# A change to a kernel

A Trainium2 kernel in Tile. Each change is traced through the code before it is run; then its result is given, and at the end why.

## The inputs

From the reference program:

~~~python
D_MODEL = 2048
BATCH = 1
SEQ = 256
DEPTH = 1
HEAD_DIM = 128
MLA_HEADS = D_MODEL // (2 * HEAD_DIM)
MOBA_HEADS = D_MODEL // (2 * HEAD_DIM)
MLA_NOPE = 128
MLA_ROPE = 64
MLA_V = 128
KV_RANK = 512
MOBA_BLOCK = 256
MOBA_TOPK = 3
Q_CHUNK = 128
MOBA_Q_CHUNK = 64
PLE_DIM = 256
ROPE_THETA = 10000.0
EPS = 1e-6
NEG = -1e30
D_FF = -(-8 * D_MODEL // (3 * 256)) * 256
MLA_Q_COLS = MLA_HEADS * (MLA_NOPE + MLA_ROPE)
MOBA_W = MOBA_HEADS * HEAD_DIM
MLA_OUT = MLA_HEADS * MLA_V
MIX_WIDTH = MLA_OUT + MOBA_W
IN_COLS = MLA_Q_COLS + KV_RANK + MLA_ROPE + 3 * MOBA_W
kernel_name = "hybrid_mla_moba_parallel_heads"
_drawn_inputs = setup_inputs
def setup_inputs(seed: int = 0) -> dict:
    key = jax.random.key(seed)
    ks = jax.random.split(key, 20)
    f32 = jnp.float32
    def w(k, shape, fan_in):
        return jax.random.normal(k, shape, f32) * (fan_in ** -0.5)
    def gain(k, shape):
        return 1.0 + 0.02 * jax.random.normal(k, shape, f32)
    x = jax.random.normal(ks[0], (BATCH, SEQ, D_MODEL), f32)
    p = jax.random.normal(ks[1], (DEPTH, BATCH, SEQ, PLE_DIM), f32)
    positions = jnp.broadcast_to(jnp.arange(SEQ, dtype=jnp.int32)[None, :], (BATCH, SEQ))
    return {
        "x": x,
        "p": p,
        "positions": positions,
        "attn_norm": gain(ks[2], (DEPTH, D_MODEL)),
        "w_in": w(ks[3], (DEPTH, D_MODEL, IN_COLS), D_MODEL),
        "kv_norm": gain(ks[4], (DEPTH, KV_RANK)),
        "w_ukv": w(ks[5], (DEPTH, KV_RANK, MLA_HEADS * (MLA_NOPE + MLA_V)), KV_RANK),
        "w_o": w(ks[6], (DEPTH, MIX_WIDTH, D_MODEL), MIX_WIDTH),
        "ffn_norm": gain(ks[7], (DEPTH, D_MODEL)),
        "w_gate": w(ks[8], (DEPTH, D_MODEL, D_FF), D_MODEL),
        "w_up": w(ks[9], (DEPTH, D_MODEL, D_FF), D_MODEL),
        "w_down": w(ks[10], (DEPTH, D_FF, D_MODEL), D_FF),
        "ple_norm": gain(ks[11], (DEPTH, D_MODEL)),
        "w_ple_gate": w(ks[12], (DEPTH, D_MODEL, D_MODEL), D_MODEL),
        "w_ple_proj": w(ks[13], (DEPTH, PLE_DIM, D_MODEL), PLE_DIM),
        "final_norm": gain(ks[14], (D_MODEL,)),
    }
def setup_inputs(seed=0):
    import zlib
    import numpy as np
    out = dict(_drawn_inputs(seed))
    spreads = {}
    factors = {'attn_norm': 8.0, 'kv_norm': 8.0, 'ffn_norm': 4.21, 'ple_norm': 8.0, 'final_norm': 2.786}
    for name, (base, spread) in spreads.items():
        noise = np.random.default_rng([zlib.crc32(name.encode()), seed]).standard_normal(out[name].shape)
        drawn = base * np.exp(spread * noise) if base else spread * noise
        out[name] = __import__('jax').numpy.asarray(drawn.astype(out[name].dtype))
    for name, factor in factors.items():
        out[name] = (out[name] * factor).astype(out[name].dtype)
    return out
~~~

## The kernel

This version passes the check below.

~~~python
from contextlib import ExitStack
import concourse.bass as bass
import concourse.tile as tile
from concourse import mybir
from concourse._compat import with_exitstack
F32 = mybir.dt.float32
F32R = mybir.dt.float32r
BF = mybir.dt.bfloat16
I32 = mybir.dt.int32
AF = mybir.ActivationFunctionType
ALU = mybir.AluOpType
AX = mybir.AxisListType
PSUM = bass.MemoryType.PSUM
SEQ, D = 256, 2048
NT = SEQ // 128
KD = D // 128
HM, HB = 8, 8
NOPE, ROPE, DH = 128, 64, 128
RANK, PLE, DFF = 512, 256, 5632
C_KV = HM * (NOPE + ROPE)
C_PE = C_KV + RANK
C_QB = C_PE + ROPE
C_KB = C_QB + HB * DH
C_VB = C_KB + HB * DH
EPS = 1e-6
NEG = -1e30
MAGIC = 12582912.0
TWO_PI = 6.283185307179586
@with_exitstack
def kernel_body(ctx, tc, x, p, positions, attn_norm, w_in, kv_norm, w_ukv, w_o, ffn_norm,
                             w_gate, w_up, w_down, ple_norm, w_ple_gate, w_ple_proj, final_norm,
                             inv_freq, out):
    nc = tc.nc
    ctx.enter_context(tc.manual_schedule())
    const = ctx.enter_context(tc.tile_pool(name="const", bufs=1))
    wpool = ctx.enter_context(tc.tile_pool(name="wpool", bufs=3))
    big = ctx.enter_context(tc.tile_pool(name="big", bufs=1))
    work = ctx.enter_context(tc.tile_pool(name="work", bufs=2))
    small = ctx.enter_context(tc.tile_pool(name="small", bufs=2))
    psum = ctx.enter_context(tc.tile_pool(name="psum", bufs=1, space=PSUM))
    bank = [psum.tile([128, 512], F32, name=f"bank{i}") for i in range(8)]
    B = {"acc": bank[0:4], "rot": bank[4:8], "next": 0}
    def obank():
        b = B["rot"][B["next"] % len(B["rot"])]
        B["next"] += 1
        return b
    def swap_banks():
        n, rot = B["next"] % len(B["rot"]), B["rot"]
        B["acc"], B["rot"], B["next"] = rot[n:] + rot[:n], B["acc"], 0
    aT = [big.tile([128, KD, SEQ], F32R, name=f"aT{i}") for i in range(2)]
    xt = big.tile([128, NT, D], F32, name="x", tag="xh")
    x_v = x.rearrange("b (t q) d -> q (b t) d", q=128)
    def load_x(dst, c0, c1):
        nc.sync.dma_start(dst[:, :, c0:c1], x_v[:, :, c0:c1])
    jp = const.tile([128, 128], I32, name="jp")
    nc.gpsimd.iota(jp, pattern=[[1, 128]], base=0, channel_multiplier=-1)
    tabs = big.tile([128, 1152], F32, name="tabs", tag="tabs")
    cos, sin = (tabs[:, i:i + 128].rearrange("q (t f) -> q t f", t=NT) for i in (0, 128))
    kpeT, mask, inv, growa, growb = tabs[:, 256:512], tabs[:, 512:896], tabs[:, 896:960], tabs[0:16, 1024:1152], tabs[0:36, 1024:1152]
    nc.sync.dma_start(growa, attn_norm.rearrange("o (k q) -> (o k) q", q=128))
    load_x(xt, 0, 256)
    posi = const.tile([128, NT], I32, name="posi")
    def load_small():
        nc.gpsimd.tensor_copy(inv[:, 0:1], xt[:, 0, 256:257])
        nc.gpsimd.dma_start(inv, bass.AP(tensor=inv_freq.tensor, offset=inv_freq.offset, ap=[[0, 128], [1, 64]]))
        nc.gpsimd.dma_start(posi, positions.rearrange("o (t q) -> q (o t)", q=128))
        for g, r0, n in ((kv_norm, 0, 4), (ffn_norm, 4, 16), (ple_norm, 20, 16)):
            nc.gpsimd.dma_start(growb[r0:r0 + n], g.rearrange("o (k q) -> (o k) q", q=128))
    warm = const.tile([128, 1], F32, name="warm0")
    nc.vector.memset(warm, 0.0)
    nc.scalar.copy(warm, warm)
    ident = const.tile([128, 128], F32, name="ident")
    nc.vector.tensor_scalar(ident, jp, 0.0, None, op0=ALU.is_equal)
    nc.vector.memset(mask[:, 128:256], 0.0)
    nc.vector.tensor_scalar(mask[:, 0:128], jp, 0.0, NEG, op0=ALU.is_gt, op1=ALU.mult)
    nc.vector.tensor_scalar(mask[:, 256:384], jp, 0.0, NEG, op0=ALU.is_gt, op1=ALU.mult)
    gain = const.tile([128, 52], F32, name="gain")
    def gains(rows, c0):
        n = rows.shape[0]
        b = obank()
        nc.tensor.transpose(b[:, 0:n], rows, ident[:n, :n])
        nc.vector.tensor_copy(gain[:, c0:c0 + n], b[:, 0:n])
    zero = work.tile([128, 512], BF, name="junk", tag="junk")
    nc.vector.memset(zero, 0.0)
    def warm_up(n):
        wb = obank()
        for _ in range(n):
            nc.tensor.matmul(wb, zero[:, 0:128], zero, start=True, stop=True)
    warm_up(4)
    gains(growa, 0)
    G_ATT, G_KV, G_FFN, G_PLE = 0, 16, 20, 36
    def split_psum(hi, lo, ps, scale=None):
        if scale is None:
            nc.scalar.copy(hi, ps)
            nc.vector.tensor_tensor(lo, ps, hi.bitcast(F32), op=ALU.subtract)
        else:
            nc.scalar.mul(hi, ps, scale)
            nc.vector.scalar_tensor_tensor(lo, ps, scale, hi.bitcast(F32), op0=ALU.mult, op1=ALU.subtract)
    def act_transpose(src, k0, g0, dst, kd0=None, scaled=False, sums=None):
        kd0 = k0 if kd0 is None else kd0
        part = src[:, :, k0 * 128:k0 * 128 + 256]
        if scaled:
            part = S["nrm"][:, (k0 // 2) % 2]
        b = obank()
        for i in range(2):
            for t in range(NT):
                nc.tensor.transpose(b[:, (2 * i + t) * 128:(2 * i + t + 1) * 128],
                                    part[:, t, i * 128:(i + 1) * 128], ident)
        if sums is None:
            for i in range(2):
                split_psum(dst[0][:, kd0 + i, :], dst[1][:, kd0 + i, :], b[:, i * 256:(i + 1) * 256],
                           gain[:, g0 + k0 + i:g0 + k0 + i + 1])
            return
        whole, some = S["nrm"][:, 2], S["nrm"][:, 3]
        for i in range(2):
            nc.scalar.mul(whole[:, i], b[:, i * 256:(i + 1) * 256], gain[:, g0 + k0 + i:g0 + k0 + i + 1])
        split_psum(dst[0][:, kd0:kd0 + 2, :], dst[1][:, kd0:kd0 + 2, :], whole)
        a11, a21, a12, a22 = (whole[:, i, t * 128:(t + 1) * 128] for i in range(2) for t in range(2))
        some = some.rearrange("q a (b c) -> q (a b) c", b=2)[:, 0:3]
        tt = nc.vector.tensor_tensor
        tt(some[:, 0], a21, a22, op=ALU.add)
        tt(some[:, 1], some[:, 0], a11, op=ALU.subtract)
        tt(some[:, 2], a21, a11, op=ALU.subtract)
        tt(sums[2], a12, some[:, 1], op=ALU.subtract)
        split_psum(sums[0], sums[1], some)
    def square_sum(src, acc):
        junk = work.tile([128, 512], BF, name="junk", tag="junk")
        nc.scalar.activation(junk[:, :src.shape[-1]], src, AF.Square, accum_out=acc)
    def make_rstd(ss, n, name):
        nt = ss.shape[1]
        v = small.tile([128, nt], F32, name="rs_v", tag="rs_v")
        nc.vector.tensor_reduce(v, ss, axis=AX.X, op=ALU.add)
        nc.vector.tensor_scalar(v, v, 1.0 / n, EPS, op0=ALU.mult, op1=ALU.add)
        s = small.tile([128, nt], F32, name="rs_s", tag="rs_s")
        nc.scalar.activation(s, v, AF.Sqrt)
        y = small.tile([128, nt], F32, name="rs_y", tag="rs_y")
        nc.vector.reciprocal(y, s)
        e = small.tile([128, nt], F32, name="rs_e", tag="rs_e")
        nc.vector.tensor_tensor(e, y, y, op=ALU.mult)
        nc.vector.tensor_tensor(e, e, v, op=ALU.mult)
        nc.vector.tensor_scalar(e, e, -0.5, 1.5, op0=ALU.mult, op1=ALU.add)
        r = const.tile([128, nt], F32, name=name)
        nc.vector.tensor_tensor(r, y, e, op=ALU.mult)
        return r
    units = []
    class Unit:
        pass
    def group(name, srcs, ks, chunks, lhs, evac, pool=None, singles=0, per=2, sums=None, sevens=(), adding=(),
              order=None, swap=False, bank0=0, deep=False):
        pairs = [ks[i:i + 1] for i in range(singles)] + [ks[i:i + per] for i in range(singles, len(ks), per)]
        st = {"banks": None, "begun": set()}
        for i, pr in enumerate(pairs):
            u = Unit()
            u.name, u.srcs, u.ks, u.chunks, u.lhs, u.st = name, srcs, pr, chunks, lhs, st
            u.first, u.last, u.evac, u.pool = i == 0, i == len(pairs) - 1, evac, pool
            u.order = order or [(c, t) for c in range(len(chunks)) for t in range(NT)]
            u.idx, u.store, u.again = i, None, None
            u.strassen, u.sevens_first, u.sevens_end = i in sevens, i in sevens[:1], i in sevens[-1:]
            u.mixed, u.sums, u.swap, u.bank0, u.deep, u.adding = len(sevens) > 0, sums, swap, bank0, deep, i in adding
            units.append(u)
    raw = {}
    RING = 12
    raws = [wpool.tile([128, 2048], F32, name=f"raw{i}", tag=f"raw{i}", bufs=1) for i in range(3)]
    ring = [wpool.tile([128, RING * 512], F32R, name=f"ring{p}", tag=f"ring{p}", bufs=1) for p in "hl"]
    more = []
    asking = [-1]
    def load(i):
        if i >= len(units) or units[i].again or i in raw:
            return
        u = units[i]
        u.asked = asking[0]
        n = sum(c1 - c0 for _, c0, c1 in u.srcs)
        nk = len(u.ks)
        if u.raw >= len(raws):
            raws.append(big.tile([128, 2048], F32, name=f"raw{u.raw}", tag=f"f1{'hl'[u.raw - 3]}"))
        r = raws[u.raw][:, 0:nk * n].rearrange("q (k c) -> q k c", k=nk)
        o = 0
        for w, c0, c1 in u.srcs:
            k0 = u.ks[0]
            nc.sync.dma_start(r[:, :, o:o + c1 - c0],
                              w[k0 * 128:(k0 + nk) * 128, c0:c1].rearrange("(k q) c -> q k c", q=128))
            o += c1 - c0
        raw[i] = r
    class Job:
        pass
    jobs, turns = [], []
    def plan(wide):
        last, at = {}, 0
        def job(i, kind, kks, places):
            nonlocal at
            u, jb = units[i], Job()
            jb.unit, jb.kind, jb.kks, jb.turn, jb.first = i, kind, kks, len(turns), None
            if u.store:
                jb.wait = len(turns) - 3
            else:
                top = RING + 4 if u.deep else RING
                while at >= top or (at < RING < at + places) or at + places > top:
                    at = 0 if at + 1 >= top else at + 1
                jb.first = at
                jb.wait = max(last.get(x, -1) for x in range(at, at + places))
                for x in range(at, at + places):
                    last[x] = len(turns)
                at += places
            jobs.append(jb)
            return jb
        order = [0, 1, 2]
        for i, u in enumerate(units):
            u.turns = []
            if u.again:
                continue
            if i == wide + 3:
                order = [3, 4] + order
            u.raw = order.pop(0)
            order.append(u.raw)
            nch, nk = len(u.chunks), len(u.ks)
            if u.strassen:
                todo = [[("11 22", (0,), 2)], [("21", (0,), 1)], [("t3 t1", (0,), 2)], [("t2 t4", (0,), 2)]]
            elif u.store or u.adding or not u.mixed:
                todo = [[("", tuple(range(nk)), nk * nch)]]
            else:
                todo = [[("", (kk,), nch)] for kk in range(nk)]
                if u.last:
                    todo = [[x for y in todo for x in y]]
            for t in todo:
                u.turns.append([job(i, *x) for x in t])
                turns.append(i)
    def parts_of(jb):
        u = units[jb.unit]
        if not hasattr(jb, "h"):
            c = sum(b - a for _, a, b in u.srcs)
            n = {"": c * len(jb.kks), "21": 512}.get(jb.kind, 1024)
            if jb.first is None:
                hl = [x.rearrange("q k c -> q (k c)") for x in parts_tile("wf", u.store, (len(jb.kks), c))]
            elif jb.first >= RING:
                if not more:
                    more.extend(big.tile([128, 2048], F32R, name=f"more{p}", tag=f"f2{p}") for p in "hl")
                o = (jb.first - RING) * 512
                hl = [x[:, o:o + n] for x in more]
            else:
                hl = [x[:, jb.first * 512:jb.first * 512 + n] for x in ring]
            jb.h, jb.l = hl
            for j, kk in enumerate(jb.kks if not jb.kind else ()):
                u.parts = getattr(u, "parts", {})
                u.parts[kk] = [x[:, j * c:j * c + c] for x in hl]
        return jb.h, jb.l
    def raw_of(jb):
        f = raw[jb.unit].rearrange("q k c -> q (k c)")
        c = f.shape[1] // len(units[jb.unit].ks)
        c0, c1 = {"11 22": (512, 1536), "21": (1536, 2048), "t3 t1": (0, 1024), "t2 t4": (1024, 2048),
                  "": (jb.kks[0] * c, (jb.kks[-1] + 1) * c)}[jb.kind]
        return f[:, c0:c1]
    def by_row_tile(n, *aps):
        return [x.rearrange("q (k c) -> q k c", k=n) for x in aps]
    def split_hi(jb, c0=0, c1=None, n=1):
        h, l, r = by_row_tile(n, *parts_of(jb), raw_of(jb))
        if units[jb.unit].adding:
            nc.scalar.mul(l, r, -1.0)
            nc.gpsimd.dma_start(l, r, accum_op=ALU.add)
        nc.scalar.copy(h[:, :, c0:c1], r[:, :, c0:c1])
    def split_lo(jb, c0=0, c1=None, n=1):
        if units[jb.unit].adding:
            return
        h, l, r = by_row_tile(n, *parts_of(jb), raw_of(jb))
        tt = nc.vector.tensor_tensor
        tt(l[:, :, c0:c1], r[:, :, c0:c1], h[:, :, c0:c1].bitcast(F32), op=ALU.subtract)
        if jb.kind in ("11 22", "21"):
            f = raw[jb.unit].rearrange("q k c -> q (k c)")
            b12, b11, b22, b21 = (f[:, 512 * j:512 * j + 512] for j in range(4))
            if jb.kind == "11 22":
                tt(b11, b12, b11, op=ALU.subtract)
                tt(b12, b12, b22, op=ALU.subtract)
                tt(b22, b22, b11, op=ALU.subtract)
            else:
                tt(b21, b21, b22, op=ALU.subtract)
    def split(jb):
        split_hi(jb)
        split_lo(jb)
    def three(b, xs, h, l, start, stop):
        xh, xl = xs
        nc.tensor.matmul(b, xh, h, start=start, stop=False)
        nc.tensor.matmul(b, xl, h, start=False, stop=False)
        nc.tensor.matmul(b, xh, l, start=False, stop=stop)
    def take_banks(u):
        banks = u.st["banks"] = u.st["banks"] or {}
        for j, ct in enumerate(u.order):
            if ct not in banks:
                banks[ct] = B["acc"][(j + u.bank0) % 4] if u.pool is None else obank()
    def begins(u, key):
        new = key not in u.st["begun"]
        u.st["begun"].add(key)
        return new
    def product(u, kks):
        end = u.last and kks[-1] == len(u.ks) - 1
        take_banks(u)
        parts = u.parts if not u.again else units[u.again].parts
        for c, t in u.order:
            c0, c1 = u.chunks[c]
            b = u.st["banks"][c, t][:, 0:c1 - c0]
            for kk in kks:
                h, l = parts[kk]
                three(b, u.lhs(u.ks[kk], t), h[:, c0:c1], l[:, c0:c1], begins(u, (c, t)), end and kk == kks[-1])
            if end:
                if u.mixed:
                    us = S["U"][:, t, c0:c1]
                    nc.vector.tensor_tensor(us, us, b, op=ALU.add)
                    u.evac(c, t, c0, c1, us)
                else:
                    u.evac(c, t, c0, c1, b)
        if end and u.mixed:
            B["acc"], B["rot"], B["next"] = u.st["free"], [u.st["banks"][ct] for ct in u.order], 0
        elif end and u.swap:
            swap_banks()
    def seven(u, turn):
        st = u.st
        if turn == 0 and u.sevens_first:
            take_banks(u)
            n = B["next"] % 4
            st["free"] = B["rot"][n:] + B["rot"][:n]
            B["rot"], B["next"] = [st["banks"][0, 1]] if u.first else [], 0
            st.update(zip(("m1", "m7", "m5", "m6"), st["free"]))
        h, l = u.turns[turn][0].h, u.turns[turn][0].l
        k = u.ks[0]
        a11, a12, a22 = u.lhs(k, 0), u.lhs(k + 1, 0), u.lhs(k + 1, 1)
        s1, s2, s3, s4 = (u.sums(k, j) for j in range(4))
        todo = ((("m1", a11), ("m3", s4)), (("m2", a12),), (("m7", s3), ("m5", s1)), (("m6", s2), ("m4", a22)))[turn]
        alone = {"m2": (1, 0), "m3": (0, 0), "m4": (1, 1)}
        for q, (m, xs) in enumerate(todo):
            b = st["banks"][alone[m]] if m in alone else st[m]
            three(b, xs, h[:, 512 * q:512 * q + 512], l[:, 512 * q:512 * q + 512], begins(u, alone.get(m, m)),
                  u.sevens_end and m not in alone)
        if turn == 3 and u.sevens_end:
            U = S["U"] = big.tile([128, NT, 1024], F32, name="U", tag="vb")
            c2, c1 = U[:, :, 0:512], U[:, :, 512:1024]
            tt = nc.vector.tensor_tensor
            nc.scalar.copy(c1[:, 0], st["m1"])
            tt(c2[:, 0], c1[:, 0], st["m6"], op=ALU.add)
            tt(c1[:, 1], c2[:, 0], st["m7"], op=ALU.add)
            tt(c2[:, 0], c2[:, 0], st["m5"], op=ALU.add)
            tt(c2[:, 1], c1[:, 1], st["m5"], op=ALU.add)
            B["rot"], B["next"] = st["free"], 0
    tasks, posts = [], []
    def add(gen, wait=0, front=False):
        tasks.insert(0 if front else len(tasks), [wait, gen])
    def step():
        for tk in list(tasks):
            if tk[0] > 0:
                tk[0] -= 1
                continue
            try:
                d = next(tk[1])
                tk[0] = (d or 1) - 1
            except StopIteration:
                tasks.remove(tk)
    def lhs_of(tiles):
        return lambda k, t: (tiles[0][:, k, t * 128:(t + 1) * 128], tiles[1][:, k, t * 128:(t + 1) * 128])
    def rotary_tables():
        pos = const.tile([128, NT], F32, name="pos")
        nc.gpsimd.tensor_copy(pos, posi)
        scr = work.tile([128, 4, NT, 64], F32, name="ra", tag="ra", bufs=1)
        ang, n, nh, pr = (scr[:, i] for i in range(4))
        eng = nc.gpsimd
        for t in range(NT):
            eng.tensor_scalar(ang[:, t], inv, pos[:, t:t + 1], None, op0=ALU.mult)
        eng.tensor_scalar(n, ang, 1.0 / TWO_PI, MAGIC, op0=ALU.mult, op1=ALU.add)
        eng.tensor_scalar(n, n, MAGIC, None, op0=ALU.subtract)
        eng.tensor_scalar(nh, n, 1.0 / 2048.0, MAGIC, op0=ALU.mult, op1=ALU.add)
        eng.tensor_scalar(nh, nh, MAGIC, 2048.0, op0=ALU.subtract, op1=ALU.mult)
        eng.tensor_tensor(n, n, nh, op=ALU.subtract)
        import numpy as np
        rest, parts = TWO_PI, []
        for _ in range(3):
            c = float(np.floor(rest / 2.0 ** (np.floor(np.log2(rest)) - 10)) * 2.0 ** (np.floor(np.log2(rest)) - 10))
            parts.append(c)
            rest -= c
        parts.append(float(np.float32(rest)))
        for c in parts:
            for m in (nh, n):
                eng.tensor_scalar(pr, m, -c, None, op0=ALU.mult)
                eng.tensor_tensor(ang, ang, pr, op=ALU.add)
        yield 3
        PI = 3.1415925
        nc.vector.tensor_scalar(ang, ang, PI, -PI, op0=ALU.min, op1=ALU.max)
        nc.vector.tensor_scalar(pr, ang, -1.0, None, op0=ALU.mult)
        nc.vector.tensor_tensor(pr, pr, ang, op=ALU.max)
        nc.vector.tensor_scalar(pr, pr, -1.0, TWO_PI / 4.0, op0=ALU.mult, op1=ALU.add)
        nc.scalar.activation(sin, ang, AF.Sin)
        nc.scalar.activation(cos, pr, AF.Sin)
    def rope(x1, x2, cs, sn, shape, o1=None, o2=None):
        n = 1
        for s in shape[1:]:
            n *= s
        names = "abc"[:len(shape) - 1]
        pat = f"q ({' '.join(names)}) -> q {' '.join(names)}"
        kw = {m: s for m, s in zip(names, shape[1:])}
        a = work.tile([128, 512], F32, name="ra", tag="ra", bufs=1)
        b = rb_tile
        a, b = a[:, :n].rearrange(pat, **kw), b[:, :n].rearrange(pat, **kw)
        o1 = x1 if o1 is None else o1
        o2 = x2 if o2 is None else o2
        tt = nc.vector.tensor_tensor
        tt(a, x1, sn, op=ALU.mult)
        tt(b, x2, sn, op=ALU.mult)
        tt(o1, x1, cs, op=ALU.mult)
        tt(o1, o1, b, op=ALU.subtract)
        tt(o2, x2, cs, op=ALU.mult)
        tt(o2, o2, a, op=ALU.add)
    att = big.tile([128, 3072], F32, name="att", tag="att")
    turn = {"P": 0, "pT": 0}
    rb_tile, kp_tile = att[:, 2304:2816], att[:, 2816:3072]
    def attention_tile(kind):
        n = turn[kind]
        turn[kind] += 1
        o = (n % 4) * 384 if kind == "P" else 1536 + (n % 2) * 384
        return att[:, o:o + 384]
    def scores(scale, qT, kT, qpe, pT):
        s = obank()
        for q, c0, nk in ((0, 0, 128), (1, 128, 256)):
            nc.tensor.matmul(s[:, c0:c0 + nk], qT[:, q * 128:(q + 1) * 128], kT[:, 0:nk],
                             start=True, stop=qpe is None)
            if qpe is not None:
                nc.tensor.matmul(s[:, c0:c0 + nk], qpe[:, q * 128:(q + 1) * 128], kpeT[:, 0:nk],
                                 start=False, stop=True)
        P = attention_tile("P")
        nc.vector.scalar_tensor_tensor(P, s[:, 0:384], scale, mask, op0=ALU.mult, op1=ALU.add)
        nm = small.tile([128, 2], F32, name="nm", tag="nm")
        sm = small.tile([128, 2], F32, name="sm", tag="sm")
        cols = ((0, 128), (128, 384))
        for q, (c0, c1) in enumerate(cols):
            nc.vector.tensor_reduce(nm[:, q:q + 1], P[:, c0:c1], axis=AX.X, op=ALU.max, negate=True)
        for q, (c0, c1) in enumerate(cols):
            nc.scalar.activation(P[:, c0:c1], P[:, c0:c1], AF.Exp, bias=nm[:, q:q + 1],
                                 accum_out=sm[:, q:q + 1])
        yield 1
        ri = small.tile([128, 2], F32, name="ri", tag="ri")
        nc.vector.reciprocal(ri, sm)
        for q, (c0, c1) in enumerate(cols):
            nc.scalar.mul(P[:, c0:c1], P[:, c0:c1], ri[:, q:q + 1])
        yield 2
        b = obank()
        for i in range(3):
            nc.tensor.transpose(b[:, i * 128:(i + 1) * 128], P[:, i * 128:(i + 1) * 128], ident)
        nc.scalar.copy(pT(), b[:, 0:384])
    def values(v, pT, oT):
        o = obank()
        nc.tensor.matmul(o[:, 0:256], v(0), pT[:, 0:256], start=True, stop=False)
        nc.tensor.matmul(o[:, 128:256], v(1), pT[:, 256:384], start=False, stop=True)
        split_psum(oT[0], oT[1], o[:, 0:256])
    def head_mla(half, i):
        hh = 4 * half + i
        st = S["kv", half]
        t = []
        def alloc():
            t.append(attention_tile("pT"))
            return t[0]
        yield from scores((NOPE + ROPE) ** -0.5, S["qk"][0][:, hh], S["qk"][1][:, hh],
                          S["qpT"][:, half, i], alloc)
        yield 1
        values(lambda kt: st[:, kt, i * 256 + 128:i * 256 + 256], t[0],
               (S["oM"][0][:, hh, :], S["oM"][1][:, hh, :]))
        S["done"] += 1
    def head_moba(hh):
        def alloc():
            if "pTb" not in S:
                S["pTb"] = big.tile([128, 8, 384], F32, name="pTb", tag="xh")
            return S["pTb"][:, hh]
        yield from scores(DH ** -0.5, S["qk"][0][:, hh], S["qk"][1][:, hh], None, alloc)
        yield 1
        S["doneB"] += 1
    S = {"done": 0, "doneB": 0}
    ssx = const.tile([128, NT, 4], F32, name="ssx")
    ssc = const.tile([128, NT, 1], F32, name="ssc")
    def x_stats(j):
        for t in range(NT):
            square_sum(xt[:, t, j * 512:(j + 1) * 512], ssx[:, t, j:j + 1])
    def prologue():
        for k in range(2, KD, 2):
            if k == 2:
                add(rotary_tables(), 1)
            if k == 8:
                gains(growb, 16)
            if k in (6, 8, 12, 14):
                x_stats({6: 0, 8: 1, 12: 2, 14: 3}[k])
            if k == 14:
                def rx():
                    S["rx"] = make_rstd(ssx, D, "rx")
                posts.append(rx)
            act_transpose(xt, k, G_ATT, aT)
            yield
    def stage_tile(n):
        return big.tile([128, NT, n], F32, name="stage", tag="stage")
    def cs_b(tab, t, nh, half):
        src = tab[:, t, ::(64 // half)] if half != 64 else tab[:, t, :]
        return src[:, None, :].to_broadcast([128, nh, half])
    def after_ga():
        def g():
            st = S["ga"]
            S["qpT"] = big.tile([128, 2, 4, SEQ], F32, name="qpT", tag="f1l")
            ckt = big.tile([128, 2, 4, SEQ], F32R, name="ckvT", tag="f1h")
            ck = [ckt[:, 0], ckt[:, 1]]
            S["ckvT"] = ck
            for t in range(NT):
                square_sum(st[:, t, 0:512], ssc[:, t, 0:1])
            kp = kp_tile.rearrange("q (t a b) -> q t a b", t=NT, a=2)
            pe = st[:, :, 512:576]
            for i in range(2):
                rope(pe[:, :, 0:32], pe[:, :, 32:64], cos[:, :, ::2], sin[:, :, ::2], [128, NT, 32],
                     kp[:, :, i, 0:32], kp[:, :, i, 32:64])
            yield 1
            S["rc"] = make_rstd(ssc, RANK, "rc")
            act_transpose(st, 0, G_KV, ck)
            act_transpose(st, 2, G_KV, ck)
            yield 1
            b = obank()
            for t in range(NT):
                nc.tensor.transpose(b[:, t * 128:(t + 1) * 128], kp[:, t].rearrange("q a b -> q (a b)"), ident)
            nc.scalar.copy(kpeT, b[:, 0:256])
        add(g())
    def transpose_heads(src, col, n, dst):
        for i0 in range(0, n, 2):
            b = obank()
            for i in range(2):
                for t in range(NT):
                    nc.tensor.transpose(b[:, (2 * i + t) * 128:(2 * i + t + 1) * 128],
                                        src[:, t, col(i0 + i):col(i0 + i) + 128], ident)
            nc.scalar.copy(dst[:, i0:i0 + 2, :], b.rearrange("q (a s) -> q a s", a=2))
            yield 1
    def qk_tile():
        if "qk" not in S:
            S["qk"] = [big.tile([128, 8, SEQ], F32, name=f"qk{i}", tag=f"f2{'hl'[i]}") for i in range(2)]
        return S["qk"]
    def after_q_mla(half):
        def g():
            st = S["q"]
            qk = qk_tile()
            qpT = S["qpT"][:, half]
            qp = qpT[:, 0:2].rearrange("q i s -> q (i s)").rearrange("q (t h r) -> q t h r", t=NT, h=4)
            s4 = st.rearrange("q t (h r) -> q t h r", h=4)
            for t in range(NT):
                rope(s4[:, t, :, 128:160], s4[:, t, :, 160:192], cs_b(cos, t, 4, 32), cs_b(sin, t, 4, 32),
                     [128, 4, 32], qp[:, t, :, 0:32], qp[:, t, :, 32:64])
            yield 1
            yield from transpose_heads(st, lambda i: i * 192, 4, qk[0][:, 4 * half:4 * half + 4])
            b = obank()
            for j in range(2):
                for t in range(NT):
                    nc.tensor.transpose(b[:, (2 * j + t) * 128:(2 * j + t + 1) * 128],
                                        qp[:, t, 2 * j:2 * j + 2, :].rearrange("q a b -> q (a b)"), ident)
            for i in range(2):
                nc.gpsimd.memset(qpT[64 - 64 * i:128 - 64 * i, i::2], 0.0)
                nc.scalar.copy(qpT[64 * i:64 * i + 64, i::2], b[64 * i:64 * i + 64].rearrange("q (h s) -> q h s", h=2))
        add(g())
    def after_kv(half):
        def g():
            st = S["kv", half]
            qk = S["qk"]
            yield 1
            yield from transpose_heads(st, lambda i: i * 256, 4, qk[1][:, 4 * half:4 * half + 4])
            yield 1
            for i in range(4):
                add(head_mla(half, i), 0, True)
                yield 1
        add(g())
    def after_qk_moba(half):
        def g():
            st = S["qkb"]
            qk = S["qk"]
            s8 = st.rearrange("q t (h r) -> q t h r", r=128)
            for h0 in (0, 4):
                for t in range(NT):
                    sh = s8[:, t, h0:h0 + 4]
                    rope(sh[:, :, 0:64], sh[:, :, 64:128], cs_b(cos, t, 4, 64), cs_b(sin, t, 4, 64), [128, 4, 64])
                    yield 1
            yield 1
            while S["done"] < 4 + 4 * half:
                yield 1
            q = transpose_heads(st, lambda i: i * 128, 4, qk[0][:, 4 * half:4 * half + 4])
            k = transpose_heads(st, lambda i: 512 + i * 128, 4, qk[1][:, 4 * half:4 * half + 4])
            for _ in zip(q, k):
                yield 1
            while S["done"] < 8:
                yield 1
            for i in range(4):
                add(head_moba(4 * half + i), 0, True)
                if half == 0 or i != 1:
                    yield 1
        add(g())
    def parts_tile(name, slot, shape=(8, SEQ)):
        return [big.tile([128, *shape], F32R, name=name + s, tag=f"{slot}{s}") for s in "hl"]
    def after_v_moba():
        def g():
            S["oB"] = parts_tile("oB", "f1")
            v = S["vb"]
            for hh in range(8):
                while S["doneB"] <= hh:
                    yield 1
                values(lambda kt: v[:, kt, hh * 128:(hh + 1) * 128], S["pTb"][:, hh],
                       (S["oB"][0][:, hh, :], S["oB"][1][:, hh, :]))
                if hh % 2 == 1:
                    yield 1
            S["h"] = big.tile([128, NT, D], F32, name="h", tag="xh")
            for j in range(4):
                load_x(S["h"], j * 512, j * 512 + 512)
        add(g(), 1)
    def simple_evac(key, alloc, rstd, after, nb=4):
        left = {"n": nb}
        def f(c, t, c0, c1, b):
            if left["n"] == nb:
                S[key] = alloc()
            nc.scalar.mul(S[key][:, t, c0:c1], b, S[rstd][:, t:t + 1])
            left["n"] -= 1
            if left["n"] == 0:
                after()
        return f
    wi, wu, wo = w_in[0], w_ukv[0], w_o[0]
    K16 = list(range(KD))
    C2 = [(0, 512), (512, 1024)]
    a_l = lhs_of(aT)
    def kv_alloc(half):
        if "uv" not in S:
            S["uv"] = big.tile([128, 2, NT, 1024], F32, name="uv", tag="xh")
        return S["uv"][:, half]
    def oM_alloc():
        S["oM"] = parts_tile("oM", "f0")
    oM_alloc()
    def ck_l(k, t):
        return lhs_of(S["ckvT"])(k, t)
    def ga_evac(c, t, c0, c1, b):
        if "ga" not in S:
            S["ga"] = stage_tile(576)
            S["vb"] = big.tile([128, NT, 1024], F32, name="vb", tag="vb")
        r = S["rx"][:, t:t + 1]
        if c == 0:
            nc.scalar.mul(S["ga"][:, t, 0:512], b, r)
        else:
            nc.scalar.mul(S["ga"][:, t, 512:576], b[:, 0:64], r)
            nc.scalar.mul(S["vb"][:, t, 0:384], b[:, 64:448], r)
            if t == 1:
                after_ga()
    group("ga", [(wi, C_KV, C_QB), (wi, C_VB, C_VB + 384)], K16, [(0, 512), (512, 960)], a_l, ga_evac, singles=2)
    group("q0", [(wi, 0, 768)], K16, [(0, 384), (384, 768)], a_l,
          simple_evac("q", lambda: stage_tile(768), "rx", lambda: after_q_mla(0)))
    group("u0", [(wu, 0, 1024)], [0, 1, 2, 3], C2, ck_l,
          simple_evac(("kv", 0), lambda: kv_alloc(0), "rc", lambda: after_kv(0)))
    group("q1", [(wi, 768, 1536)], K16, [(0, 384), (384, 768)], a_l,
          simple_evac("q", lambda: stage_tile(768), "rx", lambda: after_q_mla(1)))
    group("u1", [(wu, 1024, 2048)], [0, 1, 2, 3], C2, ck_l,
          simple_evac(("kv", 1), lambda: kv_alloc(1), "rc", lambda: after_kv(1)))
    group("qk0", [(wi, C_QB, C_QB + 512), (wi, C_KB, C_KB + 512)], K16, C2, a_l,
          simple_evac("qkb", lambda: stage_tile(1024), "rx", lambda: after_qk_moba(0)))
    group("qk1", [(wi, C_QB + 512, C_KB), (wi, C_KB + 512, C_VB)], K16, C2, a_l,
          simple_evac("qkb", lambda: stage_tile(1024), "rx", lambda: after_qk_moba(1)))
    def v_evac(c, t, c0, c1, b):
        nc.scalar.mul(S["vb"][:, t, 384 + c0:384 + c1], b, S["rx"][:, t:t + 1])
        if (c, t) == (1, 1):
            after_v_moba()
    group("v", [(wi, C_VB + 384, C_VB + 1024)], K16, [(0, 320), (320, 640)], a_l, v_evac)
    def o_l(k, t):
        tl = S["oM"] if k < 8 else S["oB"]
        return lhs_of(tl)(k % 8, t)
    ssh = const.tile([128, NT, 4], F32, name="ssh")
    ssp = const.tile([128, NT, 4], F32, name="ssp")
    ssf = const.tile([128, NT, 5], F32, name="ssf")
    def add_evac(col0, ss, after):
        left = {"n": 4}
        def f(c, t, c0, c1, b):
            h = S["h"]
            hs = h[:, t, col0 + c0:col0 + c1]
            nc.vector.tensor_tensor(hs, hs, b, op=ALU.add)
            if ss is not None:
                q = (col0 + c0) // 512
                square_sum(hs, ss[:, t, q:q + 1])
            left["n"] -= 1
            if left["n"] == 0 and after is not None:
                after()
        return f
    def norm_half(k0, g0, ss=None, name=None):
        def after():
            def g():
                for k in range(k0, k0 + 8, 2):
                    act_transpose(S["h"], k, g0, aT)
                    if k == k0 and ss is not None:
                        S[name] = make_rstd(ss, D, name)
                    if k % 4 == 2:
                        yield 1
            add(g(), 1)
        return after
    SEVENS = 4
    def ffn_norm_half(k0):
        def after():
            def g():
                if k0 == 0:
                    S["nrm"] = stage_tile(1024).rearrange("q t (a b) -> q (t a) b", a=2).rearrange(
                        "q n (u v) -> q n u v", u=2)
                    S["sums"] = big.tile([128, 2, 4, 3, 128], F32R, name="sums", tag="att")
                    if SEVENS > 4:
                        S["sums4"] = big.tile([128, 2, SEVENS - 4, 3, 128], F32R, name="sums4", tag="tabs")
                    S["s4"] = big.tile([128, SEVENS, 128], F32, name="s4", tag="vb")
                    S["rs"] = make_rstd(ssh[:, :, 0:2], D // 2, "rs")
                    yield 1
                def scale(k):
                    for t in range(NT):
                        nc.scalar.mul(S["nrm"][:, (k // 2) % 2, t], S["h"][:, t, k * 128:k * 128 + 256], S["rs"][:, t:t + 1])
                scale(k0)
                if k0:
                    scale(k0 + 2)
                yield 1
                for k in range(k0, k0 + 8, 2):
                    sums = [*(sums_of(k, i) for i in range(2)), S["s4"][:, k // 2]] if k // 2 < SEVENS else None
                    act_transpose(S["h"], k, G_FFN, aT, scaled=True, sums=sums)
                    nx = k + (4 if k0 else 2)
                    if nx < k0 + 8:
                        scale(nx)
                    if k == 8:
                        rf = make_rstd(ssh, D, "rf0")
                        S["rf"] = const.tile([128, NT], F32, name="rf")
                        nc.vector.reciprocal(S["rf"], S["rs"])
                        nc.vector.tensor_tensor(S["rf"], S["rf"], rf, op=ALU.mult)
                    yield 1
            add(g(), 1 if k0 == 0 else 0)
        return after
    def sums_of(k, i):
        return S["sums"][:, i, k // 2] if k < 8 else S["sums4"][:, i, k // 2 - 4]
    def a_sums(k, j):
        if j == 3:
            return tuple(aT[i][:, k, 128:256] for i in range(2))
        return tuple(sums_of(k, i)[:, j] for i in range(2))
    def fourth_sums():
        split_psum(*(aT[i][:, 0:2 * SEVENS:2, 128:256] for i in range(2)), S["s4"])
    group("wo0", [(wo, 0, 1024)], K16, C2, o_l, add_evac(0, ssh, ffn_norm_half(0)))
    group("wo1", [(wo, 1024, 2048)], K16, C2, o_l, add_evac(1024, ssh, ffn_norm_half(8)), swap=True, deep=True)
    ffT = {}
    def gate_evac(c, t, c0, c1, b):
        if "ff" not in S:
            S["ff"] = stage_tile(1024)
        nc.scalar.activation(S["ff"][:, t, c0:c1], b, AF.Silu, scale=S["rf"][:, t:t + 1])
        if "s4" in S and (c, t) == (1, 1):
            fourth_sums()
            S.pop("s4")
    def up_evac(ci, n, nb):
        left = {"n": nb}
        def f(c, t, c0, c1, b, off=0):
            st = S["ff"][:, t, c0 - off:c1 - off]
            nc.vector.scalar_tensor_tensor(st, b, S["rf"][:, t:t + 1], st, op0=ALU.mult, op1=ALU.mult)
            left["n"] -= 1
            if left["n"] == 0:
                turned = ff_transpose(ci, n, S.pop("ff"))
                if 0 < ci < 5:
                    S["turned"] = turned
                else:
                    add(turned, 1)
        return f
    def ff_transpose(ci, n, st):
        if ci == 5:
            ft = big.tile([128, 2, 6, SEQ], F32R, name="ffT", tag="att")
            tl = ffT[ci] = [ft[:, 0], ft[:, 1]]
        else:
            tl = ffT[ci] = parts_tile("ffT", "f0")
        for k in range(0, n // 128, 2):
            b = obank()
            for i in range(2):
                for t in range(NT):
                    nc.tensor.transpose(b[:, (2 * i + t) * 128:(2 * i + t + 1) * 128],
                                        st[:, t, (k + i) * 128:(k + i + 1) * 128], ident)
            split_psum(tl[0][:, k:k + 2, :], tl[1][:, k:k + 2, :], b.rearrange("q (a s) -> q a s", a=2))
            if k % 4 == 2:
                yield 1
    def ff_l(k, t):
        ci, kk = divmod(k, 8)
        return lhs_of(ffT[ci])(kk, t)
    wg, wup, wd = w_gate[0], w_up[0], w_down[0]
    def mixed(name, order=((1, 0), (0, 0), (1, 1), (0, 1))):
        pairs = {'g0': '0 1 2 3 4 5 6 7'}.get(name, '4 5 S0 S1 S2 S3 6 7').split()
        n = [int(x.strip("S+")) for x in pairs]
        sevens = tuple(i for i, x in enumerate(pairs) if x[0] == "S")
        return dict(ks=[2 * x + i for x in n for i in range(2)], chunks=C2, lhs=a_l, sums=a_sums, sevens=sevens,
                    adding=tuple(i for i, x in enumerate(pairs) if x[-1] == "+"), order=list(order) if sevens else None,
                    swap=not sevens, deep=True)
    def gate(ci):
        group(f"g{ci}", [(wg, ci * 1024, ci * 1024 + 1024)], evac=gate_evac, **mixed(f"g{ci}"))
    def up(ci):
        group(f"u{ci}", [(wup, ci * 1024, ci * 1024 + 1024)], evac=up_evac(ci, 1024, 4), **mixed(f"u{ci}"))
    def gate_up(ci):
        c0 = ci * 1024
        ue = up_evac(ci, 512, 2)
        def both(c, t, a0, a1, b):
            if c == 0:
                gate_evac(c, t, a0, a1, b)
            else:
                ue(c, t, a0, a1, b, 512)
        group(f"gu{ci}", [(wg, c0, DFF), (wup, c0, DFF)], evac=both,
              **mixed(f"gu{ci}", order=((0, 0), (1, 0), (0, 1), (1, 1))))
    def down(k0, k1, name, ss=None, after=(None, None), halves=(0, 1)):
        for hc in halves:
            group(f"{name}{hc}", [(wd, hc * 1024, hc * 1024 + 1024)], list(range(k0, k1)), C2, ff_l,
                  add_evac(hc * 1024, ss, after[hc]), swap=True, deep=True)
    for ci in range(5):
        gate(ci)
        if ci:
            down(8 * ci - 8, 8 * ci, f"d{ci}", halves=(0,))
        up(ci)
        if ci:
            down(8 * ci - 8, 8 * ci, f"d{ci}", after=(None, lambda: add(S.pop("turned"), 0)), halves=(1,))
    gate_up(5)
    down(32, 44, "dl", ssp, [norm_half(8 * hc, G_PLE, ssp if hc else None, "rp") for hc in range(2)])
    def p_l(k, t):
        return lhs_of([ffT[5][0][:, 4:6], ffT[5][1][:, 4:6]])(k, t)
    p_v = p[0, 0].rearrange("(t q) e -> q t e", q=128)
    def p_load():
        st = work.tile([128, NT, PLE], F32, name="ra", tag="ra", bufs=1)
        nc.sync.dma_start(st, p_v)
        fg = big.tile([128, D], F32, name="fg", tag="vb")
        S["fg"] = fg
        nc.sync.dma_start(fg, bass.AP(tensor=final_norm.tensor, offset=final_norm.offset, ap=[[0, 128], [1, D]]))
        yield 3
        b = obank()
        for i in range(2):
            for t in range(NT):
                nc.tensor.transpose(b[:, (2 * i + t) * 128:(2 * i + t + 1) * 128],
                                    st[:, t, i * 128:(i + 1) * 128], ident)
        split_psum(ffT[5][0][:, 4:6], ffT[5][1][:, 4:6], b.rearrange("q (a s) -> q a s", a=2))
    wpg, wpp = w_ple_gate[0], w_ple_proj[0]
    PE_B = {}
    def pe_evac(hc):
        def f(c, t, c0, c1, b):
            for o in range(0, 1024, 512):
                if c0 == o:
                    PE_B[hc * 1024 + c0, t] = b
        return f
    def pg_bank(b, t, col, n, off=0):
        st = S["sg"][:, t, col % 1024:col % 1024 + n]
        hs = S["h"][:, t, col:col + n]
        nc.scalar.activation(st, b[:, off:off + n], AF.Sigmoid, scale=S["rp"][:, t:t + 1])
        nc.vector.tensor_tensor(st, st, PE_B[col // 512 * 512, t][:, off:off + n], op=ALU.mult)
        nc.vector.tensor_tensor(hs, hs, st, op=ALU.add)
    def h_stats(t, col, n, i):
        square_sum(S["h"][:, t, col:col + n], ssf[:, t, i:i + 1])
    def times_gain(t, col):
        hs = S["h"][:, t, col:col + 512]
        nc.vector.tensor_tensor(hs, hs, S["fg"][:, col:col + 512], op=ALU.mult)
    def pg_evac(base):
        def f(c, t, c0, c1, b):
            if "sg" not in S:
                S["sg"] = stage_tile(1024)
            col = base + c0
            pg_bank(b, t, col, 512)
            def later():
                h_stats(t, col, 512, col // 512)
                yield 2
                times_gain(t, col)
            add(later(), 1)
            if base == 0 and (c, t) == (1, 1):
                S.pop("sg")
        return f
    def pg_last(c, t, c0, c1, b):
        h, col = S["h"], 1536
        v0 = small.tile([128, 1], F32, name="v0", tag="v0")
        nc.vector.tensor_reduce(v0, ssf[:, t, 0:3], axis=AX.X, op=ALU.add)
        nc.vector.tensor_scalar(v0, v0, 1.0 / D, EPS, op0=ALU.mult, op1=ALU.add)
        for i in range(2):
            pg_bank(b, t, col + 256 * i, 256, 256 * i)
        warm = small.tile([128, 1], F32, name="warm", tag="warm")
        nc.scalar.activation(warm, S["rp"][:, 0:1], AF.Sqrt)
        for i in range(2):
            h_stats(t, col + 256 * i, 256, 3 + i)
        last = S["sg"][:, t, 512:1024]
        nc.vector.tensor_tensor(last, h[:, t, col:D], S["fg"][:, col:D], op=ALU.mult)
        v1 = small.tile([128, 1], F32, name="v1", tag="v1")
        nc.vector.scalar_tensor_tensor(v1, ssf[:, t, 3:4], 1.0 / D, v0, op0=ALU.mult, op1=ALU.add)
        v = small.tile([128, 1], F32, name="v", tag="v")
        nc.vector.scalar_tensor_tensor(v, ssf[:, t, 4:5], 1.0 / D, v1, op0=ALU.mult, op1=ALU.add)
        s = small.tile([128, 1], F32, name="s", tag="s")
        nc.scalar.activation(s, v, AF.Sqrt)
        y = small.tile([128, 1], F32, name="y", tag="y")
        nc.vector.reciprocal(y, s)
        e = small.tile([128, 1], F32, name="e", tag="e")
        nc.vector.scalar_tensor_tensor(e, y, v, y, op0=ALU.mult, op1=ALU.mult)
        nc.vector.tensor_scalar(e, e, -0.5, 1.5, op0=ALU.mult, op1=ALU.add)
        nc.vector.tensor_scalar(h[:, t, 0:512], h[:, t, 0:512], y, e, op0=ALU.mult, op1=ALU.mult)
        nc.sync.dma_start(out_v[:, t, 0:512], h[:, t, 0:512])
        r = small.tile([128, 1], F32, name="r", tag="r")
        nc.vector.tensor_tensor(r, y, e, op=ALU.mult)
        nc.scalar.mul(h[:, t, 512:1024], h[:, t, 512:1024], r)
        nc.scalar.dma_start(out_v[:, t, 512:1024], h[:, t, 512:1024])
        nc.vector.tensor_scalar(h[:, t, 1024:1536], h[:, t, 1024:1536], y, e, op0=ALU.mult, op1=ALU.mult)
        nc.sync.dma_start(out_v[:, t, 1024:1536], h[:, t, 1024:1536])
        nc.vector.tensor_scalar(last, last, y, e, op0=ALU.mult, op1=ALU.mult)
        nc.sync.dma_start(out_v[:, t, 1536:2048], last)
    out_v = out.rearrange("b (t q) d -> q (b t) d", q=128)
    for base, n in ((0, 1024), (1024, 512)):
        group(f"pg{base}", [(wpg, base, base + n)], K16, C2[:n // 512], a_l, pg_evac(base), per=2048 // n)
        units_pe = len(units) - (3 if base else 4)
        group(f"pe{base}", [(wpp, base, base + 1024)], [0, 1], C2, p_l, pe_evac(base // 1024), pool="o")
        units.insert(units_pe, units.pop())
    n0 = len(units)
    group("pgf", [(wpg, 1536, 2048)], K16, [(0, 512)], a_l, pg_last, per=4, bank0=2)
    for t in range(NT):
        for i in range(4):
            if t:
                u = Unit()
                u.__dict__.update(units[n0 + i].__dict__)
                u.again = n0 + i
                units.append(u)
            units[n0 + 4 * t + i].order = [(0, t)]
            units[n0 + 4 * t + i].store = (None, "f2", None, "f0")[i] if not t else None
            units[n0 + 4 * t + i].bank0 = 2 + t
    wide = next(i for i, u in enumerate(units) if u.name == "g0")
    plan(wide)
    load(0)
    load(1)
    load_x(xt, 256, 512)
    load(2)
    load_small()
    load_x(xt, 512, 768)
    first = []
    for k in range(2):
        b = obank()
        first.append(b)
        for t in range(NT):
            nc.tensor.transpose(b[:, t * 128:(t + 1) * 128], xt[:, t, k * 128:(k + 1) * 128], ident)
    warm_up(4)
    split_psum(aT[0][:, 0, :], aT[1][:, 0, :], first[0][:, 0:256], gain[:, 0:1])
    split_hi(jobs[0], 0, 512)
    split_lo(jobs[0], 0, 512)
    split_psum(aT[0][:, 1, :], aT[1][:, 1, :], first[1][:, 0:256], gain[:, 1:2])
    split_hi(jobs[0], 512, 960)
    split_lo(jobs[0], 512, 960)
    split(jobs[1])
    add(prologue(), 1)
    nxt, j = 2, 0
    for i, u in enumerate(units):
        asking[0] = i
        load(i + 3)
        if i < 5:
            load_x(xt, 768 + 256 * i, 1024 + 256 * i)
        if u.name == "dl0" and u.idx == 2:
            add(p_load())
        for n in range(max(1, len(u.turns))):
            todo = []
            while nxt < len(jobs) and jobs[nxt].wait < j and jobs[nxt].unit <= i + 3 and \
                    (jobs[nxt].unit <= i + 2 or i >= wide and units[jobs[nxt].unit].asked < i):
                todo.append(jobs[nxt])
                nxt += 1
            summed = [jb for jb in todo if jb.kind in ("t3 t1", "t2 t4") and
                      any(x.unit == jb.unit and x.kind in ("11 22", "21") for x in todo)]
            ahead = [jb for jb in todo if jb not in summed] if i >= 5 else []
            for jb in ahead:
                split_hi(jb)
            if n % 2 == 0:
                step()
            for jb in todo:
                if i < 3:
                    for c0, c1 in units[jb.unit].chunks:
                        split_hi(jb, c0, c1, len(jb.kks))
                        split_lo(jb, c0, c1, len(jb.kks))
                    continue
                if jb not in ahead:
                    split_hi(jb)
                split_lo(jb)
            while posts:
                posts.pop()()
            done = jobs[nxt].unit - 1 if nxt < len(jobs) else len(units)
            for m in range(i + 4, min(done + 6, len(units)) if i >= wide else min(done + 4, wide + 3)):
                load(m)
            if u.strassen:
                seven(u, n)
            else:
                product(u, [kk for jb in u.turns[n] for kk in jb.kks] if u.turns else range(len(u.ks)))
            j += not u.again
_INS = ["x", "p", "positions", "attn_norm", "w_in", "kv_norm", "w_ukv", "w_o", "ffn_norm", "w_gate", "w_up",
        "w_down", "ple_norm", "w_ple_gate", "w_ple_proj", "final_norm"]
def kernel(**inputs):
    import numpy as np
    import concourse.bacc as bacc
    from concourse.bass_utils import run_bass_kernel_spmd
    nc = bacc.Bacc("TRN2", target_bir_lowering=False, num_devices=1)
    arrays, args = {}, []
    for name in _INS:
        a = np.ascontiguousarray(inputs[name])
        arrays[f"in_{name}"] = a
        args.append(nc.dram_tensor(f"in_{name}", a.shape, mybir.dt.from_np(a.dtype), kind="ExternalInput").ap())
    inv = (10000.0 ** (-(np.arange(64, dtype=np.float64) * 2.0 / 128.0))).astype(np.float32).reshape(1, 64)
    arrays["in_inv_freq"] = inv
    args.append(nc.dram_tensor("in_inv_freq", inv.shape, mybir.dt.from_np(inv.dtype), kind="ExternalInput").ap())
    o = nc.dram_tensor("out_h", (1, SEQ, D), F32, kind="ExternalOutput").ap()
    with tile.TileContext(nc) as tc:
        kernel_body(tc, *args, o)
    r = run_bass_kernel_spmd(nc, [arrays], core_ids=[0])
    return r.results[0]["out_h"]
~~~

## The check

Each version is built for the chip and then run in the instruction-level simulator with its race detector on. The run must end, and the outputs must be finite and agree with the reference within bounds. A version can fail by a data race, a semaphore race, a deadlock, NaN or inf, wrong values, a read of memory that it has not written, or a refusal by the build. The simulator fills memory that was never written with NaN and refuses most reads of bytes that still belong to an earlier tile. Tile gives a tile its slot at its first write; tiles of one tag take their slots in the order in which the code first writes them, while other ready work may be reordered; a deadlock over slots is found when the kernel is built.

## Change 1, to the kernel above

~~~diff
--- before.py
+++ after.py
@@ -193,8 +193,8 @@
             if u.store:
                 jb.wait = len(turns) - 3
             else:
-                top = RING + 4 if u.deep else RING
-                while at >= top or (at < RING < at + places) or at + places > top:
+                top = RING + 6 if i >= wide + 3 else RING + 4 if u.deep else RING
+                while at >= top or at + places > top or any(at < x < at + places for x in (RING, RING + 4)):
                     at = 0 if at + 1 >= top else at + 1
                 jb.first = at
                 jb.wait = max(last.get(x, -1) for x in range(at, at + places))
@@ -209,7 +209,7 @@
             if u.again:
                 continue
             if i == wide + 3:
-                order = [3, 4] + order
+                order = [3] + order
             u.raw = order.pop(0)
             order.append(u.raw)
             nch, nk = len(u.chunks), len(u.ks)
@@ -235,7 +235,13 @@
                 if not more:
                     more.extend(big.tile([128, 2048], F32R, name=f"more{p}", tag=f"f2{p}") for p in "hl")
                 o = (jb.first - RING) * 512
-                hl = [x[:, o:o + n] for x in more]
+                if o >= 2048:
+                    if len(more) == 2:
+                        most = big.tile([128, 2, 1024], F32R, name="most", tag="f1l")
+                        more.extend(most[:, x] for x in range(2))
+                    hl = [x[:, o - 2048:o - 2048 + n] for x in more[2:]]
+                else:
+                    hl = [x[:, o:o + n] for x in more[:2]]
             else:
                 hl = [x[:, jb.first * 512:jb.first * 512 + n] for x in ring]
             jb.h, jb.l = hl
~~~

### Trace

1. Hunks, in order.
 - `plan`/`job`: the top becomes 18 for every unit with `i >= wide + 3`, whether or not it is deep. A job may not straddle place 12 or 16.
 - Raw order: `[3] + order` replaces `[3, 4] + order`, so raw4 (tag `f1l`) disappears and four raw buffers rotate.
 - `parts_of`: places 16 and 17 go to a new tile `most`, [128, 2, 1024] F32R, tag `f1l`. Places 12 to 15 stay in `moreh`/`morel`, tags `f2h`/`f2l`.

2. Size and owner of `most`. It takes 2·1024·4 = 8192 bytes per partition. The earlier `f1l` tiles are qpT (2·4·256·4 = 8192) and oBl (8·256·4 = 8192), so the tag does not grow. The last reads of oB are the wo1 products. Jobs of unit wide+3 are split only once `jobs[nxt].unit <= i + 3`, that is from i = wide on, after wo1. Within `most`, place 16 gives o = 2048, so the offset is 0; place 17 gives 512. With n at most 1024 (two places) the end is 1024. In bounds, and `split_hi` and `split_lo` write it before its products. This closes.

3. Raw rotation. Which load may overwrite which raw? Units wide, wide+1 and wide+2 hold a, b, c. With `[3] + order`, wide+3 takes 3, wide+4 takes a, wide+5 takes b: period four. The loop still loads `range(i + 4, min(done + 6, len(units)))`, with `done = jobs[nxt].unit - 1`. The largest m is done+5, which shares its raw with done+1, the unit whose job `jobs[nxt]` is not yet split. With five raws done+5 shared with done, already split. Before `wide` the pairing is three raws with `done + 4`, so the bound is the raw count plus one; it is now one too large.

4. Does that load really come before the split in code order? `load(m)` issues the DMA in one turn of trip i; the split of done+1's remaining job comes in a later turn, of this trip or a later one, and reads through `raw[jb.unit]`, a view of the same tile. Tile orders the accesses as written, so the split would read the weights of done+5: finite but wrong. This would be a fault at run time, provided the build succeeds.

5. Places at the tail. Non-deep units now also reach places 12 to 15. pg, pe and pgf had top 12 before. But pgf's second unit has `.store` "f2", and `parts_tile("wf", u.store, ...)` takes `f2h`/`f2l`, the tags of `more`. Question: does any pg or pgf job at places 12 to 15 come after wf? The allocator must be run.

6. Start of the plan. ga takes 2, 2, then seven fours; with top 12 the fours sit at 4, 8, 0, 4, 8, 0, 4, leaving at = 8. Then q0, u0, q1, u1, qk0, qk1, v, wo0 are 8+2+8+2+8+8+8+8 = 52 fours. Starting at 8, the last sits at 8, leaving 12. wo1 (top 16): 12, 0, 4, 8, twice, leaving 12. g0 has eight fours: 12, 0, 4 under top 16, then 8, 12, 0, 4, 8 under top 18 (at 16 a four does not fit and wraps), leaving 12.

7. A mixed group is four twos, four times (2, 1, 2, 2), four twos.
 - From 12: twos 12, 14, 16, 0; Strassen jobs 2, 4, 5, 7 / 9, 11, 12, 14 / 16, 0, 1, 3 / 5, 7, 8, 10; twos 12, 14, 16, 0. Ends at 2.
 - From 2: 2, 4, 6, 8 / 10, 12, 13, 16 / 0, 2, 3, 5 / 7, 9, 10, 12 / 14, 16, 0, 2 / 4, 6, 8, 10. Ends at 12.
 - From 4: 4, 6, 8, 10 / 12, 14, 16, 0 / 2, 4, 5, 7 / 9, 11, 12, 14 / 16, 0, 1, 3 / 5, 7, 9, 12. Ends at 14.
 - From 16: 16, 0, 2, 4 / 6, 8, 9, 12 / 14, 16, 0, 2 / 4, 6, 7, 9 / 12, 14, 16, 0 / 2, 4, 6, 8. Ends at 10.
 
 Four fours of a down half: from 12 end 12; from 2 (2, 6, 12, 0) end 4; from 14 (0, 4, 8, 12) end 16; from 10 (12, 0, 4, 8) end 12.

8. The chain: u0 12→2; g1 →12; d1 half 0 →12; u1 →2; d1 half 1 →4; g2 →14; d2 half 0 →16; u2 →10; d2 half 1 →12; g3 →2; d3 half 0 →4; u3 →14; d3 half 1 →16; g4 →10; d4 half 0 →12; u4 →2; d4 half 1 →4; gu5 →14.

9. The tail is all fours: dl 12 units, pg0 8 and pe0 1, pg1024 4 (`per=2048 // n` = 4, one chunk) and pe1024 1, which is 26; then pgf unit 0 is number 26 and pgf unit 2 number 27, counted from 0. Units 1 and 3 are stored and take no place; repeats are skipped by `if u.again`. From 14 the first wraps to 0, so number k sits at 4·(k mod 4). Number 26 is at 8, in the ring; number 27 is at 12, in `more`. The inserted pe units change only the order of equal sizes, so the count stands.

10. Consequence for `f2`. The pool has `bufs=1`. wf's first write, the `split_hi` of pgf unit 1, needs the slot of `more`, whose release depends on all its accessors. Those now include unit 2's splits and its matmuls for t = 0, and again for t = 1 through `units[u.again].parts`. Unit 1's job precedes unit 2's in `jobs`, and its ScalarE copy is first in code order.

11. Could reordering open it? Unit 2's matmuls accumulate into the bank that unit 1's matmuls write first, and unit 1's matmuls read wf. So wf waits for `more`, `more` waits for unit 2's reads, those follow unit 1's matmuls, and those wait for wf. The cycle holds in any order of the splits. With top 12, pgf units 0 and 2 stayed in the ring and `more` was finished at dl.

12. Weighing. Two faults are certain: the raw overwritten before its split (wrong values at run time) and the `f2` slot cycle, met while the kernel is built. The build comes first, so the slot deadlock is expected to show before any value is computed. The new `most` tile itself is sound.

Verdict before the run: it deadlocks (chance of passing: 2 in 100).

### Result

The version deadlocked.

~~~text
DeadlockException: Deadlock detected!
Tile wfh_7692 (needed by I-7694, InstTensorCopy from kernel.py::265) is waiting for a slot of tag 'f2h' of pool 'big' (bufs=1); all of that tag's slots are held by moreh_2499.
If the tiles on a line above must be live at the same time, raise bufs= for their tag or give some of them another tag.
  line 991, in kernel: with tile.TileContext(nc) as tc:
~~~

## Trying a fix

Steps 10 and 11 found this cycle: `wfh_7692`, first written by I-7694, needs the only `f2h` slot, held by `moreh_2499`, which pgf unit 2 occupies from place 12. Keeping pgf in the ring breaks it. Step 3's premature raw load needs its limit lowered by one.

~~~diff
--- before.py
+++ after.py
@@ -194,5 +194,5 @@
                 jb.wait = len(turns) - 3
             else:
-                top = RING + 6 if i >= wide + 3 else RING + 4 if u.deep else RING
+                top = RING if u.name == "pgf" else RING + 6 if i >= wide + 3 else RING + 4 if u.deep else RING
                 while at >= top or at + places > top or any(at < x < at + places for x in (RING, RING + 4)):
                     at = 0 if at + 1 >= top else at + 1
@@ -966,5 +966,5 @@
                 posts.pop()()
             done = jobs[nxt].unit - 1 if nxt < len(jobs) else len(units)
-            for m in range(i + 4, min(done + 6, len(units)) if i >= wide else min(done + 4, wide + 3)):
+            for m in range(i + 4, min(done + 5, len(units)) if i >= wide else min(done + 4, wide + 3)):
                 load(m)
             if u.strassen:
~~~

Unit 0 of pgf stays at place 8 and unit 2 wraps to 0. The last job in `more` is number 23, four turns before stored unit 1; its product precedes the `wf` split, which waits only for three turns back. Four raws now admit loads through done+4, whose buffer belonged to the split unit done. Places and space do not grow. The tight margin of one turn before `wf` is the main risk left. Chance of passing: 88 in 100.

The patched version passed the check.

The pass confirms that keeping pgf's places below 12 ends the cycle over `f2h`. It leaves places 12 to 17 to the deep groups, pg and pe, so only pgf gives up its share of the wider ring. The change to `done + 5` matches four raw buffers, but neither edit was run alone, so its need is argued from the code and not proven. The patched version was not run on a chip.

## Why change 1 failed

With `bufs=1`, a tile cannot take its tag's slot until every accessor of the tile that holds it is finished. This is a rule of Tile's slots, and the build reports it as a deadlock when one of those accessors waits for the new tile. In the kernel before the change, `top = RING + 4 if u.deep else RING` kept pg, pe and pgf in the ring, so `more` had its last use in dl.

On a chip. The build stops while the instructions are being ordered, so no program exists and nothing reaches a chip.

The trace in hindsight. The forecast was right. Steps 9, 10 and 11 decided it, and they hold: the count puts pgf's third unit at place 12, its second unit's `wf` wants the same tag, and the accumulation order closes the cycle. The first run settles the slot cycle only. Steps 3 and 4 were not run by themselves, since the build stopped first. The patched version lowers that load limit as well, so its pass does not show what the old limit would have done.

To carry over. When a ring's overflow places live in a tile whose single-slot tag is reused later, replay the allocator to the last job and check that no access of a job that lands there, its split or its product, waits directly or through other work for the later tile. A changed condition, such as dropping `u.deep`, can admit groups that were kept out.
